# A change to a kernel

A Trainium2 kernel in raw Bass. Each change is traced through the code before it is run; then its result is given, and at the end why.

## The inputs

From the reference program:

~~~python
D_MODEL = 1024
BATCH = 1
SEQ = 512
DEPTH = 1
PLE_DIM = 256
D_MIX = D_MODEL
D_SSM = D_MIX // 2
SSM_GROUP = 16
N_SSM_GROUPS = D_SSM // SSM_GROUP
SSM_STATE = 64
D_SGU = D_MIX - D_SSM
SGU_CHUNK = 128
N_SGU_HEADS = 4
SGU_HEAD_DIM = D_SGU // N_SGU_HEADS
D_IN = D_SSM + 2 * D_SGU
PEER_HEADS = 8
PEER_NKEYS = 128
PEER_NEXPERTS = PEER_NKEYS * PEER_NKEYS
PEER_TOPK = 16
PEER_HALF = 128
PEER_QDIM = 2 * PEER_HALF
PEER_BLOCK = 128
EPS = 1e-6
_first_inputs = first_inputs
_narrow_inputs = first_inputs
DEPTH_2 = 2
N_META = 16
GRID_W = 64
BLOCK = 128
FRONT_PAD = BLOCK - N_META
D_FF = 4 * D_MODEL
A_HEADS = 4
A_DK = 128
A_DV = 128
A_CHUNK = 64
A_CONV = 5
A_QKW = A_HEADS * A_DK
A_VW = A_HEADS * A_DV
B_HEADS = 8
B_KV = 2
B_HD = 64
B_WIN = 128
B_QW = B_HEADS * B_HD
B_KVW = B_KV * B_HD
C_HEADS = 8
C_KV = 2
C_HD = 128
C_QW = C_HEADS * C_HD
C_KVW = C_KV * C_HD
ROPE_THETA = 10000.0
MIX_AB = A_VW + B_QW
IN_AB = sum(AB_SIZES)
IN_C = C_QW + 2 * C_KVW
def setup_inputs(seed=0):
    out = dict(first_inputs(seed))
    for name, value in second_inputs(seed + 1).items():
        if name != "x":
            out[name + "_2"] = value
    return out
def setup_inputs(seed=0):
    import zlib
    import numpy as np
    out = dict(_drawn_inputs(seed))
    spreads = {}
    factors = {'s5_a_re': 4.34,
     'attn_norm_g_2': 3.61,
     'a_out_norm_g_2': 7.008,
     'b_q_norm_g_2': 8.0,
     'b_k_norm_g_2': 8.0,
     'b_sink_2': 8.0,
     'c_q_norm_g_2': 8.0,
     'c_k_norm_g_2': 8.0}
    for name, (base, spread) in spreads.items():
        noise = np.random.default_rng([zlib.crc32(name.encode()), seed]).standard_normal(out[name].shape)
        drawn = base * np.exp(spread * noise) if base else spread * noise
        out[name] = __import__('jax').numpy.asarray(drawn.astype(out[name].dtype))
    for name, factor in factors.items():
        out[name] = (out[name] * factor).astype(out[name].dtype)
    return out
~~~

## The kernel

This version passes the check below. Parts that the changes do not touch are left out, as marked.

~~~python
from contextlib import ExitStack
import concourse.bass as bass
import numpy as np
from concourse import mybir
ALU = mybir.AluOpType
ACT = mybir.ActivationFunctionType
AX = mybir.AxisListType
F32 = mybir.dt.float32
F32R = mybir.dt.float32r
U32 = mybir.dt.uint32
P = 128
D = 1024
NB = 4
NH = 8
TOPK = 16
HK = NH * TOPK
EPS = 1e-6
RND = 12582912.0
TWO_PI = 6.283185
INV_2PI = 0.15915494309189535
LOW = -3.0e38
NT = 528
META = 16
CH = [(0, 106), (106, 106), (212, 106), (318, 106), (424, 104)]
HALF = [(0, 264), (264, 264)]
LEVELS = [1, 2, 4, 8, 16, 32, 64]
def level_masks():
    i = np.arange(P)[:, None]
    j = np.arange(P)[None, :]
    out = []
    for s in LEVELS:
        out.append(((i // (2 * s) == j // (2 * s)) & ((i // s) % 2 == 1) & ((j // s) % 2 == 0)).astype(np.float32))
    return out
def constants():
# ... lines 35 to 65 left out
    col = np.concatenate([np.arange(META) - META, np.tile(np.arange(64), rows)]).astype(f)
# ... lines 67 to 78 left out
def pack(parts):
    offs, at = {}, 0
    for name, a in parts.items():
        offs[name] = (at, a.shape[1])
        at += a.shape[1]
    whole = np.zeros((P, at), np.float32)
    for name, a in parts.items():
        whole[:a.shape[0], offs[name][0]:offs[name][0] + a.shape[1]] = a
    return whole, offs
class Tally:
    def __init__(self):
        self.n = {}
    def up(self, sem):
        self.n[id(sem)] = self.n.get(id(sem), 0) + 1
        return sem, 1
    def now(self, sem):
        return sem, self.n[id(sem)]
    def next(self, sem, few=1):
        self.n[id(sem)] = self.n.get(id(sem), 0) + few
        return sem, self.n[id(sem)]
RING = 6
NDG = 3
NQ = 2
NW = 4
NS = 3
NWIN = 2
NAT = 6
FRONT_STEPS = 76
TAIL_STEPS = 10
SETUP_STEPS = 7
# ... lines 109 to 111 left out
    def step(streams):
        while streams:
            name, total = streams[0]
            if taken.get(name, 0) < total:
                order.append(name)
                taken[name] = taken.get(name, 0) + 1
                return
            del streams[0]
    def heads(blk):
        return (taken.get(("front", blk), 0) - 35) // 5
# ... lines 122 to 164 left out
def build(nc, I, cst1, cst2, out, offs1, offs2):
    ctx = ExitStack()
    with ctx:
        emit(nc, ctx, I, cst1, cst2, out, offs1, offs2)
def emit(nc, ctx, I, cst1, cst2, out, offs1, offs2):
    ap = I
    def sem(name):
        return ctx.enter_context(nc.semaphore(name))
    def sbuf(stack, name, shape, dt=F32):
        return stack.enter_context(nc.sbuf_tensor(name, shape, dt))
    def twin(stack, name, shape):
        with ExitStack() as first:
            a = sbuf(first, name + "_value", shape)
        return a, sbuf(stack, name, shape)
    PS = ctx.enter_context(nc.psum_tensor("PS", [P, 8, 512], F32))
    bank = [PS[:, i, :] for i in range(8)]
    BIGr, BIG = twin(ctx, "BIG", [P, 8 * 1536])
    hT = BIG[:, 0:8 * NT].rearrange("p (k t) -> p k t", k=8)
    def early(stack, tag=""):
        e = {"C": sbuf(stack, tag + "C2", [P, cst2.shape[1]])}
        e["vec"] = sbuf(stack, tag + "vec2", [P, 104])
        e["bc"] = sbuf(stack, tag + "bc2", [P, 32])
        e["wr"] = sbuf(stack, tag + "wr", [P, 4, 8, P])
        e["w16"] = sbuf(stack, tag + "w16", [P, 8, 16])
        e["w16H"] = sbuf(stack, tag + "w16H", [P, 2, P])
        e["uHv"], e["uH"] = twin(stack, tag + "uH", [P, 8 * NT])
        return e
# ... lines 192 to 195 left out
    BT = sbuf(st, "BT", [P, 2, 4, P])
    CT = sbuf(st, "CT", [P, 2, 16, 32])
# ... lines 198 to 207 left out
    def cs(name, rows=P):
        a, w = offs1[name]
        return C1[0:rows, a:a + w]
    ident, ones = cs("ident"), cs("ones")
    X = sbuf(st, "X", [P, NB, D])
# ... lines 213 to 227 left out
    def vp(c, w):
        return vec[:, c:c + w].unsqueeze(2).to_broadcast([P, w, P])
    def f4(a):
        return a.rearrange("p (j t) -> p j t", t=P)
# ... lines 232 to 237 left out
    F = X[:, 1:3, :].rearrange("p a (j t) -> p (a j) t", t=P)
# ... lines 239 to 248 left out
    def turned(j):
        return [f4(rot[(i + 2 * j) % 4]) for i in range(4)]
    def qT(h):
        return W4[:, 2, 512 * (h % 2):512 * (h % 2) + 256]
    def q_bank(h):
        return bank[2 if h % 2 == 0 else 5]
    def bu_banks(j):
        return (bank[2], bank[3]) if j % 2 == 0 else (bank[4], bank[0])
# ... lines 257 to 268 left out
    dve = sem("dve_steps")
    var, root, rinv = sem("var"), sem("root"), sem("rinv")
# ... lines 271 to 285 left out
    E = early(st2, "held_")
# ... lines 287 to 290 left out
    R = BIG[:, 8448:8976]
    sq = [BIG[:, 8976:9504], BIG[:, 9504:10032]]
    qB = BIG[:, 10032:12144].rearrange("p (j t) -> p j t", j=4)
    vr2 = BIG[:, 12144:12272]
    GD, GW = twin(st2, "GW", [P, NS * 2048])
# ... lines 296 to 311 left out
        def __init__(self, whole):
            self.whole, self.at = whole, 0
        def __call__(self, shape):
            size = int(np.prod(shape[1:]))
            a = self.whole[:, self.at:self.at + size]
            self.at += size
            return a.rearrange("p (a b) -> p a b", b=shape[-1])
    ds = ExitStack()
    in_gd, in_uh = Place(GD), Place(E["uHv"])
    WD = []
# ... lines 322 to 350 left out
    def cs2(name, rows=P):
        a, w = offs2[name]
        return C2[0:rows, a:a + w]
    ident2, ones2 = cs2("ident"), cs2("ones")
    share = cs2("share")
    lm = [cs2("lm")[:, P * i:P * i + P] for i in range(7)]
    lmT = [cs2("lmT")[:, P * i:P * i + P] for i in range(7)]
    TOK = [(0, META)] + [(META + P * i, P) for i in range(4)]
    def r(a):
        return a.bitcast(F32R)
    class Span:
        def __init__(self, c0, w, parts, few):
            self.c0, self.w, self.parts, self.few = c0, w, parts, few
            self.cuts = range(c0, c0 + w * parts, few)
            self.halves = [(c0 + w * a, w) for a in range(parts)]
            self.order = [(0, x, a) for a in range(parts) for x in range(2)] + [(1, 0, a) for a in range(parts)]
        def out(self, i):
            return 2 * (i % 2) if self.parts == 2 else (0, 2, 1, 3)[i % 4]
        def cut(self, a):
            return a[:, self.c0:self.c0 + self.parts * self.w]
        def two(self, a):
            return self.cut(a).rearrange("p (a t) -> p a t", a=self.parts)
        def pair(self, b, rows=P):
            return PS[0:rows, b:b + self.parts, 0:self.w]
        def row_sums(self, i):
            c = i * self.few
            return PS[:, 4 + c // self.w, c % self.w:c % self.w + self.few]
    ALL, LATE = Span(0, 264, 2, 88), Span(META, 512, 1, P)
    def row(m, width):
        return cs2("sel")[:, 9 - m:9 - m + width]
    def back(m, width):
        return ident2[0:width, m:m + 1].to_broadcast([width, P])
# ... lines 383 to 389 left out
    def cols(w, c0):
        return w[:, :, c0:c0 + P]
    def mlp_weights(l):
        return [w for half in range(2) for w in
                [cols(ff1[l], P * m) for m in range(16 * half, 16 * half + 16)] +
                [ff2[l][:, 8 * q:8 * q + 8, P * m:P * m + P] for m in range(8) for q in (2 * half, 2 * half + 1)]]
    C_ORDER = (8, 9, 10, 11, 0, 1, 2, 3, 4, 5, 6, 7)
# ... lines 397 to 400 left out
    BEFORE_DELTA = 22
# ... lines 402 to 407 left out
    n_sq, n_sum, n_u, n_hi, lo_v, lo_g = (sem("n_" + x) for x in ("sq", "sum", "u", "high", "low_v", "low_g"))
    n_acc = sem("n_added")
# ... lines 410 to 437 left out
    def first_loads(e):
        e.dma_start(X[:, 0, :], xv[0]).then_inc(d_x0, 16)
        e.dma_start(C1[:, :], cst1).then_inc(d_v, 16)
        for at, src, rows in vec_rows:
            e.dma_start(vr[at:at + rows, :], src).then_inc(d_v, 16)
        e.dma_start(ldt, flat(ap["s5_log_dt"]).rearrange("(t g) -> g t", g=2),
                    allow_slow_non_contiguous=True).then_inc(d_v, 16)
# ... lines 445 to 458 left out
    def query_weight(e, i):
        if i < 16 * NB:
            m, slot = i % 16, i % NQ
            if i >= NQ:
                e.wait_ge(r_q, i - NQ + 1)
            e.dma_start(wqr[:, slot], wqv[:, :, m * P:(m + 1) * P]).then_inc(d_q[slot], 16)
# ... lines 465 to 486 left out
    def slot_free(e, i):
        j = i - RING
        if j < 0:
            return
        blk, k = j // 256, j % 256
        if k < HK:
            e.wait_ge(e_dot, HK * blk + k + 1)
        elif k % 2:
            e.wait_ge(e_pv, 64 * blk + (k - HK) // 2 + 1)
        else:
            e.wait_ge(e_ax, 64 * blk + (k - HK) // 2 + 1)
    def first_pool(e):
        for blk in range(NB):
            for k in range(2 * HK):
                i = 256 * blk + k
                if k < HK and k % TOPK == 0:
                    e.wait_ge(r_idx, NH * blk + k // TOPK + 1)
                slot_free(e, i)
                e.indirect_dma_start(
                    out=ring[:, i % RING, :], out_offset=None, in_=rows_u if k < HK else rows_v,
                    in_offset=bass.IndirectOffsetOnAxis(ap=eidx[:, blk % 2, k % HK:k % HK + 1], axis=0),
                ).then_inc(d_r[i % RING], 16)
    def row_there(i):
        return d_r[i % RING], 16 * (i // RING + 1)
    def turn(e, bk, src, n=4, at=0):
        for k in range(n):
            ins = e.transpose(bk[:, k * P:(k + 1) * P], src[:, (at + k) * P:(at + k + 1) * P], ident)
        return ins
# ... lines 515 to 539 left out
    def drive(e, n, j):
        for a, bk in enumerate(bu_banks(j)):
            for q in range(4):
                ins = e.matmul(bk[:, q * P:(q + 1) * P], BT[32 * j:32 * j + 32, a, q, :], xsT[32 * j:32 * j + 32, q, :],
                               start=True, stop=True)
        ins.then_inc(*n.up(f_bu))
    def project(e, lhs, half, first):
        for k in range(4):
            for c in range(2):
                ins = e.matmul(bank[first + c], lhs[:, k, :], w_out[:, 4 * half + k, 512 * c:512 * c + 512],
                               start=(k == 0), stop=(k == 3))
        return ins
    def front_tensor(e, n, blk):
# ... lines 553 to 555 left out
        yield
        turn(e, bank[1], xn, at=4).then_inc(*n.up(f_xTp))
        yield
        e.wait_ge(f_xT, 2 * blk + 1)
# ... lines 560 to 628 left out
        for half in range(2):
            turn(e, bank[half], hs, at=4 * half).then_inc(*n.up(r_hTp))
        yield
        for h in range(NH):
# ... lines 633 to 654 left out
    def expert_sum(e, n, blk, k):
        if k % 2:
            i = k // 2
            e.wait_ge(*row_there(256 * blk + HK + k))
            e.wait_ge(e_dg, 64 * blk + i + 1)
            for c in range(2):
                ins = e.matmul(bank[6 + c], dg[:, i % NDG, :], ring[:, (256 * blk + HK + k) % RING, 512 * c:512 * c + 512],
                               start=(k == 1), stop=(k == HK - 1))
            ins.then_inc(*n.up(e_pv))
    def meta_tensor(e, n):
        e.wait_ge(r_gate, NB)
        e.wait_ge(d_p, 48)
        for k in range(8):
            ins = e.transpose(bank[3][:, k * 16:k * 16 + 16], met[:, k * P:(k + 1) * P], ident[0:16, 0:16])
        ins.then_inc(*n.up(s_tp))
# ... lines 670 to 682 left out
    def tail_tensor(e, n, blk):
        e.wait_ge(e_x, blk + 1)
        for half in range(2):
            if blk:
                e.wait_ge(t_hT, 2 * blk - 1 + half)
            turn(e, bank[half], X[:, blk, :], at=4 * half).then_inc(*n.up(t_xTp))
            yield
        e.wait_ge(t_xT, 2 * blk + 2)
# ... lines 691 to 702 left out
        for half in range(2):
            turn(e, bank[half], W4[:, 2, :], at=4 * half).then_inc(*n.up(t_hTp))
            yield
    def first_tensor(e):
# ... lines 707 to 723 left out
    def sqrt(e, n, a):
        e.wait_ge(*n.next(var))
        e.activation(a, a, ACT.Sqrt).then_inc(*n.up(root))
    q16 = lambda i: tk[:, 16 * i:16 * i + 16]
# ... lines 728 to 812 left out
    def keep_hn(e, n, blk):
        e.wait_ge(r_hs, blk + 1)
        if blk:
            e.wait_ge(e_dot, HK * blk)
        e.copy(hn[:, :], hs).then_inc(*n.up(e_hn))
    def diagonal(e, n, blk, i):
        if i < 64:
            if i >= NDG:
                e.wait_ge(e_pv, 64 * blk + i - NDG + 1)
            e.mul(dg[:, i % NDG, :], ident, gact[:, 2 * i + 1:2 * i + 2]).then_inc(*n.up(e_dg))
    def weigh_scalar(e, n, blk):
        e.wait_ge(e_dot, HK * (blk + 1))
        e.activation(gact[:, :], act[:, :], ACT.Gelu).then_inc(*n.up(e_gelu))
        e.wait_ge(e_gact, blk + 1)
        for i in range(NDG - 1):
            diagonal(e, n, blk, i)
    def meta_scalar(e, n):
        e.wait_ge(s_tp, 10)
        e.copy(hT[:, :, 0:16], bank[3][:, 0:P].rearrange("p (k t) -> p k t", t=16)).then_inc(*n.up(t_met))
    def project_scalar(e, n, blk):
        e.wait_ge(t_pTp, blk + 1)
        e.copy(pT, bank[5][:, 0:256]).then_inc(*n.up(t_pT))
        yield
# ... lines 836 to 860 left out
    def first_scalar(e):
# ... lines 862 to 879 left out
        return n
    def inverse_root(e, n, dst, src, width):
        e.tensor_scalar(dst, src, 1.0 / width, EPS, ALU.mult, ALU.add).then_inc(*n.up(var))
        e.wait_ge(*n.next(root))
        e.reciprocal(dst, dst).then_inc(*n.up(rinv))
    def setup_vector(e, n):
        def own(ins):
            ins.then_inc(*n.up(dve))
            e.wait_ge(*n.now(dve))
# ... lines 889 to 954 left out
    def front_vector(e, n, blk):
        Xb = X[:, blk, :]
        up, now, nxt = n.up, n.now, n.next
        def mixed(first, scale):
            for c in range(2):
                ins = e.scalar_tensor_tensor(Xb[:, 512 * c:512 * c + 512], bank[first + c], scale,
                                             Xb[:, 512 * c:512 * c + 512], ALU.mult, ALU.add)
            return ins
# ... lines 963 to 982 left out
        e.wait_ge(*now(dve))
        e.tensor_scalar(lr, mv[:, :, 1], EPS, None, ALU.add).then_inc(*up(var))
        e.wait_ge(*nxt(root))
        e.reciprocal(lr, lr).then_inc(*up(rinv))
# ... lines 987 to 1013 left out
        for j in range(4):
# ... lines 1015 to 1035 left out
            for q in range(4):
                for a, src, dst in ((0, x1, x2), (1, x3, x4)):
                    ins = e.tensor_tensor_scan(dst[:, q, :], magv[:, 4 * q + j:4 * q + j + 1].to_broadcast([P, P]),
                                               src[:, q, :], carry[:, a, 4 * q + j:4 * q + j + 1], ALU.mult, ALU.add)
            ins.then_inc(*up(dve))
            yield
# ... lines 1042 to 1089 left out
        for h in range(NH):
# ... lines 1091 to 1122 left out
            e.wait_ge(*now(dve))
            e.tensor_scalar(iab[:, 0], ci, 4, None, ALU.logical_shift_right)
            e.tensor_scalar(iab[:, 1], ci, 15, None, ALU.bitwise_and).then_inc(*up(dve))
            e.wait_ge(*now(dve))
            e.tensor_copy(iabf, iab).then_inc(*up(dve))
# ... lines 1128 to 1153 left out
    def expert_dot(e, n, blk, k):
        i = 256 * blk + k
        row = ring[:, i % RING, :]
        e.wait_ge(*row_there(i))
        if k == 0:
            e.wait_ge(e_hn, blk + 1)
        e.tensor_tensor_reduce(row, row, hn[:, :], 1.0, 0.0, ALU.mult, ALU.add, act[:, k:k + 1]).then_inc(*n.up(e_dot))
    def weigh_vector(e, n, blk):
        e.wait_ge(*n.next(e_gelu))
        e.wait_ge(r_gate, blk + 1)
        e.tensor_tensor(gact[:, :], gact[:, :], gate[:, blk % 2, :], ALU.mult).then_inc(*n.up(e_gact))
        e.wait_ge(*n.now(e_gact))
    def expert_add(e, n, blk, k):
        if k % 2 == 0:
            i = 256 * blk + HK + k
            e.wait_ge(*row_there(i))
            if k:
                e.wait_ge(*n.now(e_ax))
            e.scalar_tensor_tensor(X[:, blk, :], ring[:, i % RING, :], gact[:, k:k + 1], X[:, blk, :],
                                   ALU.mult, ALU.add).then_inc(*n.up(e_ax))
    def experts_done(e, n, blk):
        e.wait_ge(e_pv, 64 * (blk + 1))
        e.wait_ge(*n.now(e_ax))
        for c in range(2):
            ins = e.tensor_tensor(X[:, blk, 512 * c:512 * c + 512], X[:, blk, 512 * c:512 * c + 512], bank[6 + c], ALU.add)
        ins.then_inc(*n.up(e_x))
    def tail_vector(e, n, blk):
        Xb = X[:, blk, :]
        up, now, nxt = n.up, n.now, n.next
# ... lines 1183 to 1238 left out
    def load_weight(e, i):
        slot, src = i % NW, weights[i]
        if i >= NW:
            e.wait_ge(w_lo, i - NW + 1)
        if pieces[i] == 2:
            for a in range(2):
                e.dma_start(wr[:, slot, :, 64 * a:64 * a + 64], src[:, :, a, :]).then_inc(d_f[slot], 16)
        else:
            e.dma_start(wr[:, slot], src).then_inc(d_f[slot], 16)
    def second_loads(e):
        e.dma_start(C2[:, :], cst2).then_inc(d_c2, 16)
        for at, src, rows, c0, c1 in vec2_rows:
            e.dma_start(vr2[at:at + rows, c0:c1], src).then_inc(d_c2, 16)
        for c0, name in ((0, "a_log_2"), (8, "dt_bias_2")):
            e.dma_start(bc[:, c0:c0 + 8], ap[name].rearrange("l d h -> (l d h)").partition_broadcast(P)).then_inc(d_c2, 16)
        e.dma_start(bc[:, 16:24], ap["b_sink_2"].rearrange("l h -> (l h)").partition_broadcast(P)).then_inc(d_c2, 16)
        e.dma_start(w16[:, :, :], win[:, :, 2048:2064]).then_inc(d_c2, 16)
        for i in range(NW):
            load_weight(e, i)
    def second_sync(e):
        for i in range(NW, len(weights)):
            load_weight(e, i)
        ov = out.rearrange("o (b p) d -> (o b) p d", p=P)
        for i in range(4):
            e.wait_ge(o_v, i + 1)
            e.wait_ge(o_a, i + 1)
            e.dma_start(ov[i], ot[:, i, :]).then_inc(d_o, 16)
        e.wait_ge(d_o, 64)
    INV_NORM0, INV_L2, INV_WIN, INV_AB, INV_MLP0, INV_C, INV_K, INV_Q, INV_MLP1 = range(29, 38)
    XP = [0, 25, 51, 77, 103]
    XV = [0, 13, 27, 41, 55]
    X_END = XV[4] + 13
    HEADS = [(t, h) for t in range(5) for h in range(8)]
    def mixer_order():
        order = []
        window = 0
        for i in range(125):
            order += [("delta", 0), ("delta", 1)]
            upto = 8 * (len(HEADS) // NWIN) * (i + 1) // 125
            for _ in range(upto - window):
                order += [("window", j) for j in range(NWIN)]
            window = upto
        return order
    def window_shape(t):
        tiles = [m for m in (t - 1, t, t + 1) if 1 <= m <= 4]
        return tiles, len(tiles) * P, TOK[tiles[0]][0]
    def delta_tensor(e, n, d):
        w_ = WD[d]
        up = n.up
        A, B, Cb = (bank[3 * d + i] for i in range(3))
        incl = cs2("tri") if d == 0 else cs2("triT")
        after = cs2("striT") if d == 0 else cs2("stri")
        for s in range(5):
# ... lines 1292 to 1294 left out
            g = bg[0:c, i, 0, 8 + 4 * d:12 + 4 * d]
            v4 = lambda a: a[0:c, :, 0:c]
            first, last = s == 0, s == 4
            if s:
# ... lines 1299 to 1368 left out
    def window_tensor(e, n, i):
        bk = bank[6 + i]
        up = n.up
        s_all, pt = wsc[:, i, :], wPT[:, i]
        for q, (t, h) in enumerate(HEADS[i::NWIN]):
# ... lines 1374 to 1388 left out
            e.wait_ge(y_act[i], 3 * q + 2)
            for m in range(len(tiles)):
                e.transpose(bk[:, m * P:m * P + qn], s[:, m * P:(m + 1) * P], ident2[0:qn, 0:qn])
            e.transpose(bk[0:META, 3 * P:3 * P + qn], s[:, WK:WK + META], ident2[0:qn, 0:qn]).then_inc(*up(y_pe[i]))
# ... lines 1393 to 1401 left out
    def second_tensor(e, n):
        up, now, nxt = n.up, n.now, n.next
        freed = {0: None, 1: None, 2: None, 3: None}
        count = {"out": 1, "unit": 0, "wide": 0}
        def gemm(operands, reader, sp=ALL):
            b = sp.out(count["out"])
            count["out"] += 1
            if freed[b]:
                e.wait_ge(*freed[b])
            freed[b] = nxt(reader)
            if sp.parts == 2:
                freed[b + 1] = freed[b]
            for q, src in enumerate(operands):
                i = count["unit"]
                count["unit"] += 1
                e.wait_ge(w_lo, i + 1)
                hi, lo = r(wH[i % NS]), r(wL[i % NS])
                for k in range(8):
                    x_hi, x_lo, ready = src[k]
                    if ready:
                        e.wait_ge(*ready)
                    first, last = q == 0 and k == 0, q == len(operands) - 1 and k == 7
                    for w_, x_, a in sp.order:
                        c0, w = sp.halves[a]
                        ins = e.matmul(bank[b + a][:, 0:w], (hi, lo)[w_][:, k * P:(k + 1) * P], (x_hi, x_lo)[x_][:, c0:c0 + w],
                                       start=(first and w_ == 0 and x_ == 0), stop=(last and w_ == 1))
                ins.then_inc(*up(g_done))
            return b
        def sums(lhs, src, first, last, sp=ALL):
            e.wait_ge(*nxt(n_sq))
            rows = lhs.shape[1]
            for a, (c0, w) in enumerate(sp.halves):
                ins = e.matmul(bank[4 + a][0:rows, 0:w], lhs, src[:, c0:c0 + w], start=first, stop=last)
            ins.then_inc(*up(n_sum))
        def wide_free():
            if count["wide"]:
                e.wait_ge(s_done, count["wide"])
            count["wide"] += 1
        def spread(lhs, rows):
            wide_free()
            for a, (c0, w) in enumerate(ALL.halves):
                ins = e.matmul(bank[6 + a][:, 0:w], lhs, rows[:, c0:c0 + w], start=True, stop=True)
            ins.then_inc(*up(s_sp))
        def normed():
            return [(r(uH[:, k, :]), r(uL[:, k, :]), nxt(lo_v if k % 2 else lo_g)) for k in range(8)]
        def waited(operands):
            return [(hi, lo, None) for hi, lo, _ in operands]
        def norm(inverted, sp=ALL):
            w = sp.few
            for src, ready, at in ((R, nxt(n_acc, 6), 300), (sq[1], nxt(n_sq, 8), 310)):
                e.wait_ge(*ready)
                for i, c0 in enumerate(sp.cuts):
                    ins = e.matmul(bank[5][0:w, at + i:at + i + 1], src[:, c0:c0 + w], share, start=True, stop=True)
            ins.then_inc(*up(n_sum))
            e.wait_ge(rinv, inverted)
            for i in range(len(sp.cuts)):
                ins = e.matmul(sp.row_sums(i), vec2[0:w, 98 + i:99 + i].to_broadcast([w, P]), ident2[0:w, 0:w], start=True, stop=True)
            ins.then_inc(*up(n_sum))
            return normed()
        def residual(operands, sp=ALL):
            for m in range(8):
                gemm(operands if m == 0 else [waited(o) for o in operands], h_res, sp)
        def mlp(last):
            sp = LATE if last else ALL
            ops = norm(INV_MLP1 if last else INV_MLP0, sp)
            for half in range(2):
                for m in range(16):
                    gemm([ops], m_val, sp)
                    ops = waited(ops)
                hops = [(r(hid[:, 0, m, :]), r(hid[:, 1, m, :]), nxt(lo_g)) for m in range(16)]
                residual([hops[0:8], hops[8:16]], sp)
        e.wait_ge(t_hT, 2 * NB)
        e.wait_ge(d_c2, 240)
        wide_free()
        e.transpose(bank[6][:, 0:97], vr2[0:97, :], ident2[0:97, 0:97]).then_inc(*up(s_vecp))
        ops = norm(INV_NORM0)
        e.wait_ge(n_w16, 2)
        for k in range(8):
            hi, lo, ready = ops[k]
            e.wait_ge(*ready)
            for a, (c0, w) in enumerate(ALL.halves):
                for z, (w_, x_) in enumerate(((0, hi), (0, lo), (1, hi))):
                    ins = e.matmul(bank[a][0:16, 0:w], r(w16H[:, w_, 16 * k:16 * k + 16]), x_[:, c0:c0 + w],
                                   start=(k == 0 and z == 0), stop=(k == 7 and z == 2))
        ins.then_inc(*up(b_tp))
        freed[0] = freed[1] = (b_copy, 1)
        ops = waited(ops)
        def l2(i):
            if i == 0:
                e.wait_ge(rinv, INV_L2)
                e.wait_ge(b_copy, 2)
            spread(back(i, 8), nrm[0:8, 0, :])
        for m in range(12):
            gemm([ops], c_raw)
            if m >= 10:
                l2(m - 10)
            if 1 <= m <= 8:
                sums(row(m - 1, 8), sq[(m - 1) % 2], m == 1, m == 8)
            if m == 1:
                e.wait_ge(b_copy, 1)
# ... lines 1502 to 1505 left out
        for m in range(6):
            gemm([ops], w_raw)
            l2(2 + m)
            if m:
                if m == 1:
                    e.wait_ge(rinv, INV_L2)
                sums(cs2("sel64")[:, 10 - 2 * m:20 - 2 * m], sq[(m - 1) % 2], m == 1, m == 5)
        e.wait_ge(w_raw, 6)
        e.wait_ge(s_done, count["wide"])
        for i, (c0, w) in enumerate(TOK):
# ... lines 1516 to 1536 left out
        for h in range(4):
            sums(row(h, 4), sq[h % 2], h == 0, h == 3)
        for i in range(NWIN):
            e.wait_ge(y_out[i], len(HEADS) // NWIN)
        e.wait_ge(rinv, INV_AB)
        for h in range(4):
# ... lines 1543 to 1547 left out
        def rope(m):
            e.wait_ge(c_x, C_ORDER.index(m) + 1)
            spread(cs2("rot"), qk[:, m, :])
        for i, m in enumerate(C_ORDER):
            gemm([ops], c_x)
            ops = waited(ops)
            if i in (1, 2):
                sums(row(i - 1, 2), sq[(m - 1) % 2], i == 1, i == 2)
                rope(m - 1)
            if i in (4, 5):
# ... lines 1558 to 1565 left out
            if 1 <= m <= 7:
                sums(row(m - 1, 8), sq[(m - 1) % 2], m == 1, False)
                rope(m - 1)
        sums(row(7, 8), sq[1], False, True)
        rope(7)
        e.wait_ge(rope_a, 1)
        wide_free()
        for i, (c0, w) in enumerate(TOK[1:]):
# ... lines 1574 to 1577 left out
        TILES = [(h, i) for h in range(8) for i in range(4)]
        for t in range(len(TILES) + 3):
            if t < len(TILES):
                h, i = TILES[t]
                q0, qn = TOK[1 + i]
# ... lines 1583 to 1588 left out
            u = t - 2
            if 0 <= u < len(TILES):
                e.wait_ge(a_p, u + 1)
                if u:
# ... lines 1593 to 1596 left out
            u = t - 3
            if 0 <= u < len(TILES):
                h = TILES[u][0]
                e.wait_ge(a_pT, u + 1)
# ... lines 1601 to 1616 left out
    def delta_scalar(e, n, d):
        w_ = WD[d]
        up = n.up
        A, B, Cb = (bank[3 * d + i] for i in range(3))
        for s in range(5):
            i = s if d == 0 else 4 - s
            c0, c = CH[i]
            pe, dv = XP[s], XV[s]
            v4 = lambda a: a[0:c, :, 0:c]
            heads = lambda bk, w, rows=P: bk[0:rows, 0:4 * w].rearrange("p (h t) -> p h t", h=4)
            gc, sfx, egc, esf = (w_["c"][0:c, k, 0:4] for k in range(4))
            e.wait_ge(x_dve[d], dv + 1)
# ... lines 1629 to 1656 left out
    def window_scalar(e, n, i):
        bk = bank[6 + i]
        up = n.up
        pt = wPT[:, i]
        for q, (t, h) in enumerate(HEADS[i::NWIN]):
# ... lines 1662 to 1664 left out
            s, nm, dn = wsc[0:qn, i, :], wsw[0:qn, i, 0:1], wsw[0:qn, i, 1:2]
            yield
            yield
            e.wait_ge(y_dve[i], 2 * q + 1)
            e.activation(s[:, 0:W1], s[:, 0:W1], ACT.Exp, bias=nm, accum_out=dn).then_inc(*up(y_act[i]))
            yield
            e.wait_ge(y_dve[i], 2 * q + 2)
            e.mul(s[:, 0:W1 - 1], s[:, 0:W1 - 1], dn).then_inc(*up(y_act[i]))
            yield
            yield
            e.wait_ge(y_pe[i], 3 * q + 2)
            e.copy(pt[:, 0:len(tiles), 0:qn], bk[:, 0:len(tiles) * P].rearrange("p (m t) -> p m t", t=P)[:, :, 0:qn])
            e.copy(pt[0:META, 3, 0:qn], bk[0:META, 3 * P:3 * P + qn]).then_inc(*up(y_act[i]))
            yield
            yield
            yield
    def second_scalar(e, n):
        up, now, nxt = n.up, n.now, n.next
        count = {"split": 0, "unit": 0, "out": 0, "sq": 0, "norm": 0}
        limit = [BEFORE_DELTA]
        def high(i):
            e.wait_ge(d_f[i % NW], loaded[i])
            if i >= NS:
                e.wait_ge(g_done, i - NS + 1)
            e.copy(r(wH[i % NS]), wr[:, i % NW].rearrange("p k n -> p (k n)")).then_inc(*up(w_hi))
        def output(units=1):
            for _ in range(units):
                count["unit"] += 1
                while count["split"] < min(count["unit"] - 1 + NS, limit[0]):
                    high(count["split"])
                    count["split"] += 1
        def out_bank(sp=ALL):
            count["out"] += 1
            return sp.out(count["out"])
        def squared(make):
            count["sq"] += 1
            if count["sq"] > 2:
                e.wait_ge(n_sum, count["sq"] - 2)
            make().then_inc(*up(n_sq))
        def square_tile(k, sp=ALL):
            if k >= 2:
                e.wait_ge(n_acc, count["norm"] + max(k - 2, 1))
            e.activation(sp.cut(sq[k % 2]), sp.cut(hT[:, k, :]), ACT.Square).then_inc(*up(n_sq))
            if k == 7:
                count["norm"] += 6
                count["sq"] += 2
        def high_half(dst, src):
            e.copy(r(dst), src).then_inc(*up(n_hi))
        def norm(sp=ALL):
            sqrt(e, n, vec2[0:sp.few, 98:98 + len(sp.cuts)])
            for k in range(8):
                e.wait_ge(*nxt(n_u))
                high_half(sp.cut(uH[:, k, :]), sp.cut(uT[:, k, :]))
        def residual(units, squares, sp=ALL):
            for m in range(8):
                output(units)
                out_bank()
                e.wait_ge(*nxt(h_res))
                if squares:
                    square_tile(m, sp)
        def mlp(last):
            sp = LATE if last else ALL
            norm(sp)
            for half in range(2):
                for m in range(16):
                    output()
                    b = out_bank(sp)
                    e.wait_ge(g_done, count["unit"])
                    e.activation(sp.two(sq[m % 2]), sp.pair(b), ACT.Relu).then_inc(*up(m_relu))
                    e.wait_ge(*nxt(m_val))
                    high_half(sp.cut(hid[:, 0, m, :]), sp.cut(value[:, m % 2, :]))
                residual(2, half and not last, sp)
        e.wait_ge(t_hT, 2 * NB)
        e.wait_ge(d_c2, 240)
        for k in range(8):
            square_tile(k)
        e.activation(bc[:, 24:32], bc[:, 0:8], ACT.Exp).then_inc(*up(v_tab))
        w16f = w16[:, :, :].rearrange("p k n -> p (k n)")
        e.copy(r(w16H[:, 0]), w16f).then_inc(*up(n_w16))
        norm()
        e.wait_ge(b_tp, 1)
        e.copy(ALL.two(ba), PS[0:16, 0:2, 0:264]).then_inc(*up(b_copy))
        for m in range(12):
            output()
            b = out_bank()
            e.wait_ge(g_done, count["unit"])
            if m >= 2:
                e.wait_ge(c_acc, m - 1)
            e.copy(ALL.two(raw[:, m % 2, 2:2 + NT]), ALL.pair(b)).then_inc(*up(c_raw))
            e.wait_ge(c_acc, m + 1)
            e.activation(conv[:, m, :], acc[:, m % 2, :], ACT.Silu).then_inc(*up(c_silu))
            if m < 8:
                e.wait_ge(*now(c_silu))
                squared(lambda: e.activation(sq[m % 2], conv[:, m, :], ACT.Square))
            if m == 1:
                e.wait_ge(b_tp, 2)
# ... lines 1761 to 1775 left out
        for m in range(6):
# ... lines 1777 to 1781 left out
            if m < 5:
                e.wait_ge(*now(w_raw))
                squared(lambda: e.activation(sq[m % 2], dst, ACT.Square))
        sqrt(e, n, nrm[0:10, 1, :])
        e.wait_ge(v_tp, 1)
# ... lines 1787 to 1800 left out
        for d in range(2):
            e.wait_ge(x_dve[d], X_END)
        limit[0] = len(weights)
        for h in range(4):
            squared(lambda: e.activation(sq[h % 2], oT[:, h, :], ACT.Square))
        for i in range(BEFORE_DELTA, BEFORE_DELTA + NS):
            high(i)
# ... lines 1808 to 1812 left out
        for i in range(NWIN):
            e.wait_ge(y_out[i], len(HEADS) // NWIN)
        for k in range(4, 8):
            high_half(uH[:, k, :], uT[:, k, :])
# ... lines 1817 to 1819 left out
        for i, m in enumerate(C_ORDER):
# ... lines 1821 to 1823 left out
            if m < 10:
                gcol = 93 if m < 8 else 94
                squared(lambda: e.activation(ALL.two(sq[m % 2]), ALL.pair(b), ACT.Square))
                e.mul(ALL.two(qk[:, m, :]), ALL.pair(b), vec2[:, gcol:gcol + 1]).then_inc(*up(c_x))
            else:
# ... lines 1829 to 1858 left out
    def delta_pool(e, n, d):
        w_ = WD[d]
        up = n.up
        lvT = lmT if d == 0 else lm
        for s in range(5):
            i = s if d == 0 else 4 - s
            c0, c = CH[i]
            pe, dv, ac = XP[s], XV[s], 11 * s
            v4 = lambda a: a[0:c, :, 0:c]
            wide = lambda v: v.unsqueeze(2).to_broadcast([c, 4, P])
            beta = bg[0:c, i, 0, 4 * d:4 * d + 4]
            esf, bge = w_["c"][0:c, 3, 0:4], w_["c"][0:c, 4, 0:4]
# ... lines 1871 to 1893 left out
    def second_pool(e):
        n = Tally()
        up, nxt = n.up, n.next
        count = {"split": 0, "unit": 0, "hi": 0}
        limit = [BEFORE_DELTA]
        def low(i):
            e.wait_ge(w_hi, i + 1)
            e.tensor_tensor(r(wL[i % NS]), wr[:, i % NW].rearrange("p k n -> p (k n)"), wH[i % NS], ALU.subtract).then_inc(*up(w_lo))
        def output(units=1):
            for _ in range(units):
                count["unit"] += 1
                while count["split"] < min(count["unit"] - 1 + NS, limit[0]):
                    low(count["split"])
                    count["split"] += 1
        def low_half(dst, value_, hi, mine=True):
            count["hi"] += 1
            if mine:
                e.wait_ge(n_hi, count["hi"])
                e.tensor_tensor(r(dst), value_, hi, ALU.subtract).then_inc(*up(lo_g))
        def norm(sp=ALL):
            for k in range(8):
                low_half(sp.cut(uL[:, k, :]), sp.cut(uT[:, k, :]), sp.cut(uH[:, k, :]), k % 2 == 0)
        def residual(units):
            for m in range(8):
                output(units)
        def mlp(last):
            sp = LATE if last else ALL
            norm(sp)
            for half in range(2):
                for m in range(16):
                    output()
                    low_half(sp.cut(hid[:, 1, m, :]), sp.cut(value[:, m % 2, :]), sp.cut(hid[:, 0, m, :]))
                residual(2)
# ... lines 1927 to 1933 left out
        for name in mixer_order():
            if name in parts:
                next(parts[name])
        limit[0] = len(weights)
        for i in range(BEFORE_DELTA, BEFORE_DELTA + NS):
            low(i)
# ... lines 1940 to 1951 left out
    def delta_vector(e, n, d):
        w_ = WD[d]
        up = n.up
# ... lines 1955 to 1957 left out
        for s in range(5):
# ... lines 1959 to 1961 left out
            first, last = s == 0, s == 4
            v4 = lambda a: a[0:c, :, 0:c]
            heads = lambda bk, w, rows=P: bk[0:rows, 0:4 * w].rearrange("p (h t) -> p h t", h=4)
            wide = lambda m: m[0:c, 0:c].unsqueeze(1).to_broadcast([c, 4, c])
            beta = bg[0:c, i, 0, 4 * d:4 * d + 4]
            gc, sfx, egc, esf, bge = (w_["c"][0:c, k, 0:4] for k in range(5))
# ... lines 1968 to 2040 left out
        up = n.up
# ... lines 2042 to 2054 left out
            e.tensor_copy(s[:, WK + META:W1], bc[0:qn, 16 + h:17 + h]).then_inc(*up(dve))
            e.wait_ge(*n.now(dve))
            e.tensor_reduce(nm, s[:, 0:W1], AX.X, ALU.max, negate=True).then_inc(*up(y_dve[i]))
            yield
            yield
            e.wait_ge(y_act[i], 3 * q + 1)
            e.reciprocal(dn, dn).then_inc(*up(y_dve[i]))
            yield
            yield
            yield
            yield
            e.wait_ge(y_pe[i], 3 * q + 3)
            e.tensor_copy(uT[64 * hh:64 * hh + 64, 4 + h // 2, q0:q0 + qn], bk[64 * hh:64 * hh + 64, 0:qn]).then_inc(*up(y_out[i]))
            yield
    def second_vector(e, n):
        up, now, nxt = n.up, n.now, n.next
        count = {"unit": 0, "out": 0, "hi": 0, "sum": 0}
        def output(units=1, sp=ALL):
            count["unit"] += units
            count["out"] += 1
            return sp.out(count["out"])
        def summed(k=1):
            count["sum"] += k
            e.wait_ge(n_sum, count["sum"])
        def inverse(dst, src, scale):
            e.tensor_scalar(dst[0], src, scale, EPS, ALU.mult, ALU.add).then_inc(*up(var))
            e.wait_ge(*nxt(root))
            e.reciprocal(dst[1], dst[1]).then_inc(*up(rinv))
            e.wait_ge(*now(rinv))
        def low_half(dst, value_, hi, mine=True):
            count["hi"] += 1
            if mine:
                e.wait_ge(n_hi, count["hi"])
                e.tensor_tensor(r(dst), value_, hi, ALU.subtract).then_inc(*up(lo_v))
        def add_square(k, sp=ALL):
            e.wait_ge(*nxt(n_sq, 2 if k == 1 else 1))
            if k == 6:
                nxt(n_sq)
            if k == 1:
                e.tensor_tensor(sp.cut(R), sp.cut(sq[0]), sp.cut(sq[1]), ALU.add).then_inc(*up(n_acc))
            else:
                e.wait_ge(*now(n_acc))
                e.tensor_tensor(sp.cut(R), sp.cut(R), sp.cut(sq[k % 2]), ALU.add).then_inc(*up(n_acc))
        def norm(gcol, sp=ALL):
            summed()
            part = lambda at: bank[5][0:sp.few, at:at + len(sp.cuts)]
            few = vec2[0:sp.few, 98:98 + len(sp.cuts)]
            e.tensor_scalar(few, part(300), EPS, None, ALU.add).then_inc(*up(dve))
            e.wait_ge(*now(dve))
            e.tensor_tensor(few, few, part(310), ALU.add).then_inc(*up(var))
            e.wait_ge(*nxt(root))
            e.reciprocal(few, few).then_inc(*up(rinv))
            e.wait_ge(*now(rinv))
            summed()
            for k in range(8):
                e.scalar_tensor_tensor(sp.two(uT[:, k, :]), sp.two(hT[:, k, :]), vec2[:, gcol + k:gcol + k + 1], sp.pair(4),
                                       ALU.mult, ALU.mult).then_inc(*up(n_u))
                low_half(sp.cut(uL[:, k, :]), sp.cut(uT[:, k, :]), sp.cut(uH[:, k, :]), k % 2 == 1)
        def residual(units, squares, sp=ALL):
            for m in range(8):
                b = output(units, sp)
                if squares and m >= 2:
                    add_square(m - 1, sp)
                e.wait_ge(g_done, count["unit"])
                e.tensor_tensor(sp.two(hT[:, m, :]), sp.two(hT[:, m, :]), sp.pair(b), ALU.add).then_inc(*up(h_res))
        def mlp(l, last):
            sp = LATE if last else ALL
            norm(16 + 8 * l, sp)
            for half in range(2):
                for m in range(16):
                    b = output(1, sp)
                    e.wait_ge(*nxt(m_relu))
                    if m >= 2:
                        e.wait_ge(lo_g, lows[0] + m - 1)
                    e.tensor_tensor(sp.two(value[:, m % 2, :]), sp.two(sq[m % 2]), sp.pair(b), ALU.mult).then_inc(*up(m_val))
                    count["hi"] += 1
                lows[0] += 16
                residual(2, half and not last, sp)
        lows = [0]
        e.wait_ge(s_vecp, 2)
        e.tensor_copy(vec2[:, 0:97], bank[6][:, 0:97]).then_inc(*up(s_done))
        e.wait_ge(*now(s_done))
        e.tensor_scalar(vec2[:, 97:98], vec2[:, 95:96], 0.125, None, ALU.mult).then_inc(*up(dve))
        e.wait_ge(*now(dve))
        for k in range(1, 7):
            add_square(k)
        norm(0)
        lows[0] += 4
        for i in range(2):
            for c0 in (0, NT + 2):
                ins = e.memset(raw[:, i, c0:c0 + 2], 0.0)
        ins.then_inc(*up(dve))
        e.wait_ge(*now(dve))
        def scaled(dst, factor):
            e.wait_ge(*nxt(s_sp))
            e.scalar_tensor_tensor(ALL.two(dst), ALL.two(dst), factor, ALL.pair(6), ALU.mult, ALU.mult).then_inc(*up(s_done))
        def l2(i):
            scaled(conv[:, i, :], 128 ** -0.5 if i < 4 else 1.0)
        for m in range(12):
            output()
            rw, ac = raw[:, m % 2, :], acc[:, m % 2, :]
            cw = lambda j: vec2[:, 32 + 12 * j + m:33 + 12 * j + m]
            e.wait_ge(*nxt(c_raw))
            if m >= 2:
                e.wait_ge(c_silu, m - 1)
            e.tensor_scalar(ac, rw[:, 0:NT], cw(0), None, ALU.mult).then_inc(*up(dve))
            for j in range(1, 5):
                e.wait_ge(*now(dve))
# ... lines 2163 to 2165 left out
            if m == 8:
                summed(8)
                inverse((ALL.two(nrm[0:8, 0, :]), nrm[0:8, 0, :]), ALL.pair(4, 8), 1.0)
        e.wait_ge(b_copy, 2)
        rate_rows = ((106, slice(0, 4)), (104, slice(4, 5)))
        line = lambda k, w, c: bc[0:w, k:k + 8].unsqueeze(1).to_broadcast([w, c.stop - c.start, 8])
        for w, c in rate_rows:
            ins = e.tensor_tensor(bg[0:w, c, 2, 0:8], bg[0:w, c, 0, 8:16], line(8, w, c), ALU.add)
        ins.then_inc(*up(dve))
        e.wait_ge(*now(dve))
        for w, c in rate_rows:
            e.tensor_scalar(bg[0:w, c, 1, 8:16], bg[0:w, c, 2, 0:8], 0.0, None, ALU.max)
            ins = e.tensor_scalar(bg[0:w, c, 1, 0:8], bg[0:w, c, 2, 0:8], -1.0, None, ALU.mult)
        ins.then_inc(*up(dve))
        e.wait_ge(*now(dve))
# ... lines 2181 to 2188 left out
        for w, c in rate_rows:
            ins = e.tensor_scalar(bg[0:w, c, 1, 8:16], bg[0:w, c, 1, 8:16], -1.0, None, ALU.mult)
        ins.then_inc(*up(dve))
        e.wait_ge(*now(dve))
# ... lines 2193 to 2196 left out
        for m in range(6):
            output()
            l2(2 + m)
        summed(5)
        inverse((ALL.two(nrm[0:10, 1, :]), nrm[0:10, 1, :]), ALL.pair(4, 10), 1.0 / 64)
        for m in range(4):
# ... lines 2203 to 2213 left out
        for name in mixer_order():
            next(parts[name])
        summed(4)
        inverse((ALL.two(R[0:4]), R[0:4]), ALL.pair(4, 4), 1.0 / P)
        for d in range(2):
# ... lines 2219 to 2229 left out
        lows[0] += 4
        nxt(n_sq, 17)
        residual(1, True)
        lows[0] += 4
# ... lines 2234 to 2236 left out
        def rope(m):
            dst, x1, x2 = qk[:, m, :], ct[:, m % 2, 0, :], ct[:, m % 2, 1, :]
            e.wait_ge(*nxt(s_sp))
            e.tensor_tensor(x1, dst, cs2("cos"), ALU.mult)
            e.tensor_tensor(ALL.two(x2), ALL.pair(6), ALL.two(cs2("sin")), ALU.mult).then_inc(*up(s_done))
            e.wait_ge(*now(s_done))
            e.tensor_tensor(dst, x1, x2, ALU.add).then_inc(*up(rope_b))
        for i, m in enumerate(C_ORDER):
# ... lines 2245 to 2247 left out
            if i == 2:
                summed(2)
                inverse((ALL.two(R[0:2]), R[0:2]), ALL.pair(4, 2), 1.0 / P)
            if i in (4, 5):
# ... lines 2252 to 2261 left out
        rope(7)
        summed(8)
        e.tensor_scalar(ALL.two(rq), ALL.pair(4, 8), 1.0, 128 * EPS, ALU.mult, ALU.add).then_inc(*up(rope_a))
        e.wait_ge(*nxt(root))
        e.reciprocal(rqc[:, :], rqc[:, :]).then_inc(*up(rinv))
        e.wait_ge(*now(rinv))
        for t in range(32 + 3):
# ... lines 2269 to 2276 left out
            if 0 <= u < 32:
# ... lines 2278 to 2280 left out
                e.wait_ge(*now(dve))
                e.tensor_scalar(s, s, dn, None, ALU.mult).then_inc(*up(a_p))
            u = t - 3
            if 0 <= u < 32:
# ... lines 2285 to 2289 left out
        lows[0] += 8
        nxt(n_sq, 10)
        residual(1, True, LATE)
        lows[0] += 4
# ... lines 2294 to 2298 left out
    def sync(e):
        first_sync(e)
        second_sync(e)
    def gpsimd(e):
        first_pool(e)
        second_pool(e)
    def scalar(e):
        second_scalar(e, first_scalar(e))
    def vector(e):
        second_vector(e, first_vector(e))
    def tensor(e):
        second_tensor(e, first_tensor(e))
# ... lines 2311 to 2315 left out
_INS = ['x', 'p', 'ln_mix_g', 'w_in', 's5_a_re', 's5_a_im', 's5_log_dt', 's5_b_re', 's5_b_im', 's5_c_re', 's5_c_im',
# ... lines 2317 to 2321 left out
def kernel(**inputs):
# ... lines 2323 to 2326 left out
    for name in _INS:
        a = np.ascontiguousarray(inputs[name])
        arrays["in_" + name] = a
        aps[name] = nc.dram_tensor("in_" + name, a.shape, mybir.dt.from_np(a.dtype), kind="ExternalInput").ap()
# ... lines 2331 to 2334 left out
    k1 = nc.dram_tensor("cst1", c1.shape, F32, kind="ExternalInput").ap()
    k2 = nc.dram_tensor("cst2", c2.shape, F32, kind="ExternalInput").ap()
    out = nc.dram_tensor("out_0", (1, 512, D), F32, kind="ExternalOutput").ap()
# ... lines 2338 to 2341 left out
~~~

## The check

Each version is built for the chip and then run in the instruction-level simulator with its race detector on. The run must end, and the outputs must be finite and agree with the reference within bounds. A version can fail by a data race, a semaphore race, a deadlock, NaN or inf, wrong values, a read of memory that it has not written, or a refusal by the build. The simulator fills memory that was never written with NaN and refuses most reads of bytes that still belong to an earlier tile.

## Change 1, to the kernel above

~~~diff
--- before.py
+++ after.py
@@ -1452,7 +1452,7 @@
                 e.wait_ge(*ready)
                 for i, c0 in enumerate(sp.cuts):
                     ins = e.matmul(bank[5][0:w, at + i:at + i + 1], src[:, c0:c0 + w], share, start=True, stop=True)
-            ins.then_inc(*up(n_sum))
+                ins.then_inc(*up(n_sum))
             e.wait_ge(rinv, inverted)
             for i in range(len(sp.cuts)):
                 ins = e.matmul(sp.row_sums(i), vec2[0:w, 98 + i:99 + i].to_broadcast([w, P]), ident2[0:w, 0:w], start=True, stop=True)
@@ -1707,7 +1707,7 @@
             e.activation(sp.cut(sq[k % 2]), sp.cut(hT[:, k, :]), ACT.Square).then_inc(*up(n_sq))
             if k == 7:
                 count["norm"] += 6
-                count["sq"] += 2
+                count["sq"] += 3
         def high_half(dst, src):
             e.copy(r(dst), src).then_inc(*up(n_hi))
         def norm(sp=ALL):
@@ -2101,6 +2101,7 @@
             few = vec2[0:sp.few, 98:98 + len(sp.cuts)]
             e.tensor_scalar(few, part(300), EPS, None, ALU.add).then_inc(*up(dve))
             e.wait_ge(*now(dve))
+            summed()
             e.tensor_tensor(few, few, part(310), ALU.add).then_inc(*up(var))
             e.wait_ge(*nxt(root))
             e.reciprocal(few, few).then_inc(*up(rinv))
~~~

### Trace

1. Hunks in order.
   - Tensor `norm`: `ins.then_inc(*up(n_sum))` moves into the outer loop over `(R, ..., 300)` and `(sq[1], ..., 310)`. It touches `n_sum` and bank 5.
   - Scalar `square_tile`: at `k == 7`, `count["sq"]` grows by 3 instead of 2. It touches the threshold of `squared`'s wait on `n_sum`.
   - Vector `norm`: one more `summed()` before the add that reads `part(310)`. It touches `n_sum`, `vec2` columns 98 onwards and bank 5.

2. Increments in tensor `norm`. The moved line sits beside `for i, c0`, not inside it, so it runs once per outer trip. For ALL, `sp.cuts` is `range(0, 528, 88)`, which gives 6 cuts. The first six matmuls write columns 300 to 305 and `n_sum` becomes 1. The next six write 310 to 315 and `n_sum` becomes 2. After `e.wait_ge(rinv, inverted)`, the row sums make it 3. LATE has cuts 16, 144, 272, 400 with w = 128, so four columns each and again three increments. Matmuls complete in order by the Trainium skill's TensorE page, so an increment on the last of each batch covers the batch.

3. Do the vector counts match? The first norm waits for 1, reads `part(300)`, waits for 2, reads `part(310)`, then after `rinv` waits for 3 and reads `sp.pair(4)`. The later `summed(8)` at `m == 8` waits for 3 + 8 = 11, and tensor has issued 3 + 8 by then. The counts agree, also at the last norm, since each norm adds three on both sides.

4. Does the scalar count match? After the first eight squares `count["sq"]` is 3. The first `squared` makes it 4 and waits for 2, already passed once `rinv` was reached. The third makes it 6 and waits for 4, which is 3 plus the first `sums`, the reader of `sq[0]`. A middle one, `m = 5`, makes it 9 and waits for 7 = 3 + 4, the sum over m = 3 that read `sq[1]`. Exactly the needed reader is awaited; the old step of 2 would have been one short. Neither a deadlock nor an early overwrite arises here.

5. Can the extra wait deadlock? Tensor's second batch needs `nxt(n_sq, 8)`. The eighth square waits only for `n_acc` at `count["norm"] + 5`, which vector has supplied before reaching `norm`. Tensor does not need `rinv` until after its second increment. So the wait for 2 is always met.

6. What does vector do between `n_sum` 1 and 2? It runs `e.tensor_scalar(few, part(300), EPS, None, ALU.add)`, with `part = lambda at: bank[5][0:sp.few, at:at + len(sp.cuts)]`. For ALL that reads bank 5, partitions 0 to 87, columns 300 to 305. Meanwhile tensor goes on to `e.wait_ge(*ready)` for `n_sq` 8 and issues `e.matmul(bank[5][0:w, at + i:at + i + 1], ...)` at 310 to 315, on the same partitions.

7. Is there an edge from that read to those writes? Vector signals `dve` after the read; tensor does not wait on it there. Tensor waits on `n_sq`, raised by scalar's square 7. That square is released by `n_acc` 5, which vector raised before the read. Tensor's own `n_acc` 6 is also before the read. The first wait of tensor on anything later from vector is `rinv`, after both batches. In the other direction the new `summed()` comes after the `tensor_scalar`, so it orders only the `part(310)` read. Nothing orders the read of 300 against the writes at 310.

8. Do disjoint columns close it? The bytes differ: 300..305 against 310..315. `start=True` clears written bits over the bank and not data, so values would stay right. But the Trainium skill's PSUM page says that a TensorE write and a VectorE read of one bank and 32-partition quadrant collide even at disjoint columns. Here quadrants 0 to 2 are shared (all four for LATE). Formerly the only increment came after both batches, so tensor was idle on bank 5 during both reads.

9. How likely is the overlap? Square 7 and the last add both start after `n_acc` 5, so `n_sq` 8 stands at or near the moment `n_acc` 6 does. Tensor then runs into the second batch right behind the first increment, just when vector wakes. The windows meet at the first norm and can meet again in the later ones.

10. The remaining accesses. The add that reads `few` follows `e.wait_ge(*now(dve))`, and `part(310)` is covered by `n_sum` 2. Row sums into banks 4 and 5 follow `rinv`, so both reads are over. All operands are as before. Some readers of `n_sum` may lie in left-out lines of `second_vector` and `second_scalar`; the printed counts are relative and carry the shift.

11. Weighing: the semaphore arithmetic is consistent, and no value is disturbed in the bytes. The fault is vector's `part(300)` read with tensor's writes at 310 in bank 5, unordered on every schedule. The forecast is a PSUM bank conflict reported at the first `norm`; the remaining doubt is whether a detector judging only bytes would let it pass.

Verdict before the run: it fails with a data race (chance of passing: 25 in 100).

### Result

The version failed with a data race.

~~~text
PsumBankConflict: PSUM bank conflict (core 0): DVE READ(PS) and the earlier PE WRITE(PS) both use PSUM bank 5, partitions 0-31, and nothing orders them: the earlier instruction is PE instruction #1907 and engine DVE is only synchronized with PE instructions through #1901.
Prior Instruction I-17423 :  PE Matmult out=[dt.float32@PS_set+2875:[[4096, 88], [1, 1]]] in=[dt.float32@held_C2_set+4933:[[5190, 128], [1, 1]], dt.float32@BIG_set+9944:[[12288, 128], [1, 88]]] start_tensor_calc=True stop_tensor_calc=True tile_size=(128, 128) tile_position=(0, 0)  update:S[n_sum]++1
Current Instruction I-12613 : DVE TensorScalarPtr wait:S[n_sum]>=1 out=[dt.float32@held_vec2_set+98:[[104, 88], [1, 6]]] in=[dt.float32@PS_set+2860:[[4096, 88], [1, 6]], 0.000001] op0=AluOpType.add reverse0=False op1=AluOpType.bypass reverse1=False apply_transpose=False is_tensor_scalar_addr=False is_scalar_tensor_tensor=False is_tensor_tensor_scan=False negate_second_output=False  update:S[dve_steps]++1
~~~

## Trying a fix

Steps 6 to 8 found it. The message's DVE read is `part(300)`, columns 300 to 305 of bank 5, released by `n_sum` 1; PE #1907 is the last write of the batch at 310 to 315, while DVE is ordered only through #1901. The batches need separate banks: bank 4 stays idle until `rinv`.

~~~diff
--- before.py
+++ after.py
@@ -1449,8 +1449,8 @@
         def norm(inverted, sp=ALL):
             w = sp.few
-            for src, ready, at in ((R, nxt(n_acc, 6), 300), (sq[1], nxt(n_sq, 8), 310)):
+            for b, src, ready, at in ((5, R, nxt(n_acc, 6), 300), (4, sq[1], nxt(n_sq, 8), 310)):
                 e.wait_ge(*ready)
                 for i, c0 in enumerate(sp.cuts):
-                    ins = e.matmul(bank[5][0:w, at + i:at + i + 1], src[:, c0:c0 + w], share, start=True, stop=True)
+                    ins = e.matmul(bank[b][0:w, at + i:at + i + 1], src[:, c0:c0 + w], share, start=True, stop=True)
                 ins.then_inc(*up(n_sum))
             e.wait_ge(rinv, inverted)
@@ -2098,10 +2098,10 @@
         def norm(gcol, sp=ALL):
             summed()
-            part = lambda at: bank[5][0:sp.few, at:at + len(sp.cuts)]
+            part = lambda b, at: bank[b][0:sp.few, at:at + len(sp.cuts)]
             few = vec2[0:sp.few, 98:98 + len(sp.cuts)]
-            e.tensor_scalar(few, part(300), EPS, None, ALU.add).then_inc(*up(dve))
+            e.tensor_scalar(few, part(5, 300), EPS, None, ALU.add).then_inc(*up(dve))
             e.wait_ge(*now(dve))
             summed()
-            e.tensor_tensor(few, few, part(310), ALU.add).then_inc(*up(var))
+            e.tensor_tensor(few, few, part(4, 310), ALU.add).then_inc(*up(var))
             e.wait_ge(*nxt(root))
             e.reciprocal(few, few).then_inc(*up(rinv))
~~~

The early read uses bank 5 while the second batch writes bank 4. Both reads end before `rinv`, which releases the row sums. Earlier readers of bank 4 precede the awaited `n_acc` 6 or `n_sq` 8 on their engines, so the bank is free at every norm. Counts stay at three per norm. The remaining risk is a left-out line with an absolute `n_sum` count or another use of bank 4. Chance of passing: 90 in 100.

The patched version passed the check.

The pass confirms that separate banks cure the conflict, with no order added and all three lines of the change kept. It also bears out the forecast's assumption, partly about left-out lines, that bank 4 is free at each norm. The patch gives up no overlap: the read of the first batch may still run beside the second batch. No printed place needs the same mend. The patched version was not run on a chip.

## Why change 1 failed

The rule that decides the case is on the Trainium skill's PSUM page: two engines may not use one PSUM bank and 32-partition quadrant unordered, even at disjoint columns.

In the passing kernel the single increment stood after both batches, and tensor then waited for `rinv`, so vector's two reads of bank 5 met no write.

A chip would be exposed too: the same page reports `PSUM_COLLISION` and mostly wrong read data when such accesses coincide.

The trace in hindsight. The forecast was right, and for the reported cause. Steps 6 to 8 decided it.

Two steps hold only at the first norm. Step 5 says that the eighth square waits only for `n_acc`, but inside `residual` scalar also waits for `h_res` before each square. Step 9 puts `n_sq` 8 at or near `n_acc` 6, but inside `residual` vector makes the sixth add before it raises the last `h_res`, so square 7 starts only after that add. Neither changes the forecast, because vector raises the last `h_res` before it enters `norm`.

The recount agrees with steps 2 and 4: three `n_sum` increments per norm, cuts of 6 and 4, and scalar waits of 2, 4 and 7 for the first, third and sixth `squared`.

The result settles step 11's doubt: for this PE write and DVE read in PSUM the detector judges by bank and quadrant and not by bytes. Step 9's estimate of real overlap is not tested by it. Step 10 left readers of `n_sum` in left-out lines open; the pass of the patched version, which keeps the new increment, makes a miscount there unlikely.

To carry over. When one semaphore increment after two matmul batches is split into one per batch, check whether the reader released early shares a PSUM bank and quadrant with the batch still being written. Disjoint columns do not separate them.
